# A change to a kernel

A Trainium2 kernel in raw Bass. Each change is traced through the code before it is run; then its result is given, and at the end why.

## The inputs

From the reference program:

~~~python
D_MODEL = 1024
BATCH = 1
SEQ = 1024
DEPTH = 1
DEC_BATCH = 1
DEC_SEQ = 256
PAST_LEN = 128
GRID_W = 64
D_MIX = D_MODEL
NA_HEADS = 8
NA_HEAD_DIM = D_MIX // 2 // NA_HEADS
NA_KH = 8
NA_KW = 16
DIFF_HEADS = 4
DIFF_HALF_DIM = D_MIX // 2 // DIFF_HEADS // 2
DIFF_V_DIM = 2 * DIFF_HALF_DIM
W_NA = NA_HEADS * NA_HEAD_DIM
W_DIFF = DIFF_HEADS * DIFF_V_DIM
D_IN = 3 * W_NA + 3 * W_DIFF
Q_BLOCK = 128
T5_BUCKETS = 32
T5_MAX_DIST = 128
N_EXPERTS = 16
CAPACITY_FACTOR = 2
D_EXPERT = 2816
EPS = 1e-6
kernel_name = 'hymba_na_diff_ec_encoder'
_drawn_inputs = setup_inputs
def setup_inputs(seed: int = 0) -> dict:
    key = jax.random.key(seed)
    ks = jax.random.split(key, 20)
    f32 = jnp.float32
    nrm = lambda k, shape, s: (jax.random.normal(k, shape, f32) * s)
    return {
        'x_prompt': nrm(ks[0], (BATCH, SEQ, D_MODEL), 1.0),
        'x_sample': nrm(ks[1], (DEC_BATCH, DEC_SEQ, D_MODEL), 1.0),
        'mix_norm_w': 1.0 + nrm(ks[2], (DEPTH, D_MODEL), 0.02),
        'w_in': nrm(ks[3], (DEPTH, D_MODEL, D_IN), D_MODEL ** -0.5),
        'na_rpb': nrm(ks[4], (DEPTH, NA_HEADS, 2 * NA_KH - 1, 2 * NA_KW - 1), 0.2),
        'na_norm_w': 1.0 + nrm(ks[5], (DEPTH, NA_HEAD_DIM), 0.02),
        't5_table': nrm(ks[6], (T5_BUCKETS, DIFF_HEADS), 0.2),
        'lambda_q1': nrm(ks[7], (DEPTH, DIFF_HALF_DIM), 0.1),
        'lambda_k1': nrm(ks[8], (DEPTH, DIFF_HALF_DIM), 0.1),
        'lambda_q2': nrm(ks[9], (DEPTH, DIFF_HALF_DIM), 0.1),
        'lambda_k2': nrm(ks[10], (DEPTH, DIFF_HALF_DIM), 0.1),
        'subln_w': 1.0 + nrm(ks[11], (DEPTH, DIFF_V_DIM), 0.02),
        'w_out': nrm(ks[12], (DEPTH, D_MIX, D_MODEL), D_MIX ** -0.5),
        'ffn_norm_w': 1.0 + nrm(ks[13], (DEPTH, D_MODEL), 0.02),
        'w_router': nrm(ks[14], (DEPTH, D_MODEL, N_EXPERTS), D_MODEL ** -0.5),
        'w_gate': nrm(ks[15], (DEPTH, N_EXPERTS, D_MODEL, D_EXPERT), D_MODEL ** -0.5),
        'w_up': nrm(ks[16], (DEPTH, N_EXPERTS, D_MODEL, D_EXPERT), D_MODEL ** -0.5),
        'w_down': nrm(ks[17], (DEPTH, N_EXPERTS, D_EXPERT, D_MODEL), D_EXPERT ** -0.5),
        'final_norm_w': 1.0 + nrm(ks[18], (D_MODEL,), 0.02),
    }
def setup_inputs(seed=0):
    import zlib
    import numpy as np
    out = dict(_drawn_inputs(seed))
    spreads = {}
    factors = {'na_norm_w': 3.61,
     'lambda_k1': 189.248,
     'lambda_q2': 6.619,
     'lambda_k2': 8.0,
     'subln_w': 5.106,
     'ffn_norm_w': 4.322,
     'final_norm_w': 24.401,
     'lambda_q1': 64.0}
    for name, (base, spread) in spreads.items():
        noise = np.random.default_rng([zlib.crc32(name.encode()), seed]).standard_normal(out[name].shape)
        drawn = base * np.exp(spread * noise) if base else spread * noise
        out[name] = __import__('jax').numpy.asarray(drawn.astype(out[name].dtype))
    for name, factor in factors.items():
        out[name] = (out[name] * factor).astype(out[name].dtype)
    return out
~~~

## The kernel

This version passes the check below. Parts that the changes do not touch are left out, as marked.

~~~python
import math
import numpy as np
import concourse.bass as bass
from concourse import mybir
from concourse.alu_op_type import AluOpType as ALU
F32 = mybir.dt.float32
F32R = mybir.dt.float32r
BF16 = mybir.dt.bfloat16
U32 = mybir.dt.uint32
ACT = mybir.ActivationFunctionType
AX_X = mybir.AxisListType.X
P = 128
D = 1024
KT = D // P
NPR, NSA = 1024, 256
T = NPR + NSA
TT = T // P
TPR = NPR // P
# ... lines 19 to 23 left out
NE, FF = 16, 2816
FT = FF // P
CP, CS = 2 * NPR // NE, 2 * NSA // NE
CT = CP + CS
EPS = 1e-6
SCALE = 0.125
# ... lines 30 to 83 left out
PAIRS = FT // 2
# ... lines 85 to 93 left out
LOADS, PIECES = expert_loads(), expert_pieces()
NLD, NPC, GU = len(LOADS), len(PIECES), 2 * PAIRS
HALF = (NPC - GU) // 2
PIECE_END = [max(k for k, p in enumerate(PIECES) if p[1] == ld) for ld in range(NLD)]
EVICTS = GU + KT
FIN_AT = {NPC - 6: (0, 1), NPC - 5: (2, 3), NPC - 4: (4, 5), NPC - 3: (6, 7), NPC - 2: (8, 9)}
LOWS_FIRST = (GU + 1, GU + 3, GU + 5, GU + HALF + 2, GU + HALF + 4)
PARTS = 5
# ... lines 102 to 110 left out
class Own:
    def __init__(self, eng, sem):
        self.eng, self.sem, self.n, self.base = eng, sem, 0, 0
    def __call__(self, ins):
        ins.then_inc(self.sem, 1)
        self.n += 1
    def wait(self):
        self.eng.wait_ge(self.sem, self.base + self.n)
    def loop(self, i, per):
        self.start, self.per, self.base, self.n = self.n, per, i * per, self.n
    def end(self, turns):
        assert self.n - self.start == self.per, (self.n - self.start, self.per)
        self.n, self.base = self.start + turns * self.per, 0
def build(nc, x_prompt, x_sample, mix_norm_w, w_in, na_rpb, na_norm_w, t5_table, lambda_q1,
# ... lines 125 to 130 left out
    G_d = nc.dram_tensor("bias_rows", (GW, NA_H * NDR, P + GW), F32).ap()
    F_d = nc.dram_tensor("t5_rows", (DF_H, 2 * NPR), F32).ap()
    Fs_d = nc.dram_tensor("t5_shifted", (DF_H, P, 2 * NPR + P), F32).ap()
# ... lines 134 to 139 stand in the diff
        return yp[t * P:(t + 1) * P, :] if t < TPR else ys[(t - TPR) * P:(t - TPR + 1) * P, :]
    def row_of_all(ap1d, n):
        return bass.AP(ap1d.tensor, ap1d.offset, [[0, P], [1, n]])
    K = 1024
    BASE = (nc.sbuf_base + 63) // 64 * 64
    top = [0]
    def at(name, shape, dt, off):
        size = int(np.prod(shape[1:])) * (2 if dt == BF16 else 4)
        top[0] = max(top[0], off + size)
        return nc.alloc_sbuf_tensor_at(name, list(shape), dt, offset=BASE + off)
    def after(name, shape, dt):
        off, size = place[0], int(np.prod(shape[1:])) * (2 if dt == BF16 else 4)
        place[0] += -(-size // 32) * 32
        return at(name, shape, dt, off)
# ... lines 154 to 159 left out
    V = at("V", [P, TT, 512], F32, 110 * K)
# ... lines 161 to 189 left out
    identf = after("identf", [P, P], F32)
# ... lines 191 to 230 left out
    one = at("one", [P, P], BF16, 77 * K + 896)
    g_rest = at("g_rest", [P, TT, NE], F32, 79 * K)
    place[0] = R0
    aff = after("aff", [P, TT, NE], F32)
# ... lines 235 to 244 stand in the diff
    wl = at("wl", [P, NCV, CVW], BF16, 32 * K)
    hx = at("hx", [P, FT, 2 * CT], F32R, 48 * K)
    hb = at("hb", [P, FT, CT], BF16, 76 * K)
    X = at("X", [P, KT, 2 * CT], F32R, 85 * K)
    Xb = at("Xb", [P, KT, CT], BF16, 95 * K)
    xe = at("xe", [P, D], F32, 98 * K)
# ... lines 251 to 257 stand in the diff
    gg = at("gg", [P, 2, CT], F32, 121 * K + 512)
# ... lines 259 to 265 stand in the diff
    S = nc.alloc_psum_tensor("S", [P, 2, 1024], F32)
    PT = nc.alloc_psum_tensor("PT", [P, 2, 512], F32)
    OG = nc.alloc_psum_tensor("OG", [P, 2, 512], F32)
    O, G = OG[:, 0, :], OG[:, 1, :]
    x_banks = [PT[:, 0, :], PT[:, 1, :], O, G]
    slots = [b[:, :, 0:2 * CT] for b in (S[:, 0, :].rearrange("p (m n) -> p m n", m=2),
# ... lines 272 to 279 stand in the diff
    rows_in = sem("rows_in")
    G_out, F_out, Fs_out = sem("G_out"), sem("F_out"), sem("Fs_out")
    dve_own, act_own, pool_own = sem("dve_own"), sem("act_own"), sem("pool_own")
# ... lines 283 to 312 left out
    aff_ps, cutoff_ps, chosen_ready, pos_ps = sem("aff_ps"), sem("cutoff_ps"), sem("chosen_ready"), sem("pos_ps")
    ng_ready = sem("ng_ready")
    wrt_in = sem("wrt_in")
# ... lines 316 to 321 stand in the diff
    up_added = sem("up_added")
    hidden_made, hidden_hi, hidden_ready, hidden_b = (sem("hidden_made"), sem("hidden_hi"),
                                                      sem("hidden_ready"), sem("hidden_b"))
    xturned, x_hi, x_split, x_b = sem("xturned"), sem("x_hi"), sem("x_split"), sem("x_b")
    ysum_ready, yturned, y_copied = sem("ysum_ready"), sem("yturned"), sem("y_copied")
# ... lines 327 to 363 left out
    with nc.Block() as block:
        @block.sync
        def _(sp):
# ... lines 367 to 459 left out
            for n in range(NE * NLD):
                if n >= NST:
                    sp.wait_ge(split, (n - NST) // NLD * NPC + PIECE_END[(n - NST) % NLD] + 1)
                sp.dma_start(load_dst(n), load_src(n)).then_inc(stage_in[n % NST], 16)
# ... lines 464 to 470 stand in the diff
                if t in (3, 7):
                    sp.wait_ge(split, (NE - 1) * NPC + PIECE_END[NLD - 3 + (t == 7)] + 1)
                sp.dma_start(fin[t][:, :], acc_d[t * P:(t + 1) * P, :]).then_inc(fin_in[t], 16)
# ... lines 474 to 482 left out
        def _(pe):
            def turn(f, blocks):
                if f >= 2:
                    pe.wait_ge(turned_copied, f - 1)
                for m, src in enumerate(blocks):
                    mm = pe.transpose(PT[0:src.shape[1], f % 2, m * P:(m + 1) * P], src, identf[:, :])
                mm.then_inc(turned, 1)
# ... lines 490 to 493 left out
            def v_tile(n, hi, lo, t):
# ... lines 495 to 500 left out
                for k in range(KT):
                    mm = three(S[:, n // 2 % 2, n % 2 * 512:n % 2 * 512 + cols], hT_h[:, k, tok], hT_l[:, k, tok],
                               hi[:, k, :], lo[:, k, :], k == 0, k == KT - 1)
                mm.then_inc(v_ready, 1)
            def project(j, c, k0, k1):
# ... lines 506 to 513 left out
                for k in range(k0, k1):
                    mm = three(out, w_h[i][:, k, :], w_l[i][:, k, :], hT_h[:, k, t0:t0 + ln], hT_l[:, k, t0:t0 + ln],
                               k == 0, k == KT - 1)
                if k1 == KT:
                    mm.then_inc(fill_ready, 1)
# ... lines 519 to 523 left out
            def scores(s):
# ... lines 525 to 537 left out
                for at_, key, ln in chunks:
                    kk = slice(k0 + key, k0 + key + ln)
                    for n, (a, b) in enumerate(((Qh, Kh), (Qh, Kl), (Ql, Kh))):
                        for hf in range(2):
                            rows = slice(64 * hf, 64 * hf + 64)
                            mm = pe.matmul(S[:, hf, at_:at_ + ln], a[rows, q], b[j % 2][rows, kk],
# ... lines 544 to 561 left out
            def values(s):
# ... lines 563 to 567 left out
                if s < NAS:
                    kt0, nk, _, _ = na_window(t)
                    nb = na_blocks(t)
                    for b in range(nb):
                        n = min(P, nk - b * P)
                        for hf in range(2):
                            mm = pe.matmul(O[64 * hf:64 * hf + 64, 0:P],
                                           V[0:n, kt0 + b, cols.start + 64 * hf:cols.start + 64 * hf + 64],
                                           PTs[0:n, hf * nb + b, :], start=(b == 0), stop=(b == nb - 1))
                else:
                    k0, nk = df_keys(t)
                    for b in range(nk // P):
                        mm = pe.matmul(O[:, 0:P], PTs[:, b, :], V[:, k0 // P + b, cols],
# ... lines 581 to 642 left out
            def y_turn(t):
                pe.wait_ge(y_in[t % 2], 32 * (t // 2 + 1))
                for c in range(2):
                    turn(wo_fill["y", t] + c, [yt[t % 2][:, b * P:(b + 1) * P] for b in range(4 * c, 4 * c + 4)])
            def wo_half(t, c):
# ... lines 648 to 654 left out
                for k in range(KT):
                    mm = three(S[:, t % 2, cols], yT_h[:, t % 2, k, :], yT_l[:, t % 2, k, :],
# ... lines 657 to 659 left out
            def router(t):
# ... lines 661 to 666 left out
                for k in range(KT):
                    mm = pe.matmul(G[:, 0:NE], h2T[:, k, :], wrt[:, k, :],
                                   start=(k == 0), stop=(k == KT - 1))
                mm.then_inc(logits_ready, 1)
            def aff_turn(t):
# ... lines 672 to 674 left out
                pe.transpose(O[0:NE, 256:256 + P], aff[:, t, :], identf[:, :]).then_inc(aff_ps, 1)
# ... lines 676 to 694 left out
            pe.transpose(S[:, 0, 0:48], least[:, :], identf[0:48, 0:48]).then_inc(cutoff_ps, 1)
# ... lines 696 to 700 left out
            for t0, t1 in ((0, TPR), (TPR, TT)):
                for t in range(t0, t1):
                    if t + 1 < t1:
                        count(ranks[:, :, t + 1:t1, :], one,
                              chosen[:, :, t, :].unsqueeze(2).to_broadcast([P, 2, t1 - t - 1, NE]))
                    mm = count(ranks[:, 1, t0:t1, :], one,
                               chosen[:, 0, t, :].unsqueeze(1).to_broadcast([P, t1 - t0, NE]), last=t == TT - 1)
            mm.then_inc(pos_ps, 1)
            def index_list(n):
                pe.wait_ge(onehot_ready, n)
                if n >= 3:
                    pe.wait_ge(y_copied, 4 * (n - 2))
                for t in range(TPR):
# ... lines 714 to 742 stand in the diff
                pe.matmul(out, w, x, start=first, stop=False, skip_group_check=True)
            def low(out, w, x, last):
                return pe.matmul(out[:, 0:CT], w, x, start=False, stop=last, skip_group_check=True)
            def gate_and_up(e, k0):
                for k in (k0, k0 + 1):
                    pe.wait_ge(rounded, e * NPC + k + 1)
                    if k >= 3:
                        pe.wait_ge((gate_added, up_added)[(k - 3) % 2], e * PAIRS + (k - 3) // 2 + 1)
                    elif e:
                        pe.wait_ge(ysum_ready, (e - 1) * KT + 2 * k + 4)
                    whk, out = piece_conv(wh, e * NPC + k), gu_slot(e, k)
                    for m in range(2):
                        for kt in range(KT):
                            high(out[:, m, :], whk[:, kt, m * P:(m + 1) * P], X[:, kt, :], kt == 0)
                for k in (k0, k0 + 1):
                    pe.wait_ge(split, e * NPC + k + 1)
                    wlk, out = piece_conv(wl, e * NPC + k), gu_slot(e, k)
                    for m in range(2):
                        for kt in range(KT):
                            mm = low(out[:, m, :], wlk[:, kt, m * P:(m + 1) * P], Xb[:, kt, :], kt == KT - 1)
                    mm.then_inc(pieces_done, 1)
            def down_highs(e, ks, cs, last):
                half_ = (ks[0] - GU) // HALF
                for k in ks:
                    f0, nf = PIECES[k][2:]
                    pe.wait_ge(rounded, e * NPC + k + 1)
# ... lines 769 to 771 left out
                    for c in cs:
                        d = 4 * half_ + c
                        if f0 == 0:
# ... lines 775 to 780 left out
                            if d >= 6:
                                pe.wait_ge(ysum_ready, e * KT + d - 5)
                        for f in range(nf):
                            mm = pe.matmul(down_bank(e, d), whk[:, f, c * P:(c + 1) * P], hx[:, f0 + f, :],
                                           start=(f0 + f == 0), stop=(last and f0 + f == FT - 1), skip_group_check=True)
                return mm
            def down_lows(e, ks, cs, last):
                half_ = (ks[0] - GU) // HALF
                for k in ks:
                    f0, nf = PIECES[k][2:]
                    pe.wait_ge(split, e * NPC + k + 1)
# ... lines 792 to 794 left out
                    for c in cs:
                        for f in range(nf):
                            mm = low(down_bank(e, 4 * half_ + c), wlk[:, f, c * P:(c + 1) * P], hb[:, f0 + f, :],
                                     last and f0 + f == FT - 1)
                    if cs[-1] == 3 and last:
                        mm.then_inc(pieces_done, 1)
            def down(e, ks, cs, lows_first=False):
                if lows_first:
                    down_lows(e, ks, cs, False)
                    mm = down_highs(e, ks, cs, True)
                    if cs[-1] == 3:
                        mm.then_inc(pieces_done, len(ks))
# ... lines 807 to 809 left out
            def next_x_turn(e, q):
                if q < 2:
                    pe.wait_ge(y_copied, 4 * e)
                else:
                    pe.wait_ge(x_split, 4 * (e + 1) + q - 1)
                x_turn(q, q % 2)
            for e in range(NE):
                pe.wait_ge(x_split, 4 * (e + 1))
                pe.wait_ge(x_b, 4 * (e + 1))
                for k in range(NPC):
                    if k < GU:
                        if k % 2:
                            gate_and_up(e, k - 1)
                    elif k == GU + HALF:
                        down(e, (k, k + 1), (0, 1))
                        down(e, (k, k + 1), (2, 3))
                    elif k == NPC - 1:
                        down(e, (k,), (0, 1))
                        down(e, (k,), (2, 3), lows_first=True)
                    elif k != GU + HALF + 1:
                        down(e, (k,), (0, 1, 2, 3), lows_first=k in LOWS_FIRST)
                    if k == 1 and e:
# ... lines 832 to 843 stand in the diff
                        next_x_turn(e, 2)
                        next_x_turn(e, 3)
                    if k == GU + HALF + 1:
                        for q in (0, 1):
                            pe.wait_ge(ysum_ready, e * KT + 2 * q + 2)
                            if e + 1 < NE:
# ... lines 850 to 860 stand in the diff
                act.wait_ge(va_in[w], 16)
                act.activation(va_h[w][:, :, :], va_st[w][:, :, :], ACT.Copy).then_inc(va_rounded, 1)
            def w_round(n, parts=(0, 1)):
                u = UNIT[n]
                act.wait_ge(w_in, 16 * (u + 1))
                if n[0] == "v":
                    if n[1] == 0:
                        act.wait_ge(fill_ready, CHUNKS * JOBS + 3)
                    elif n[1] == 3:
# ... lines 870 to 883 left out
                for m in parts:
                    k = slice(m * KT // 2, (m + 1) * KT // 2)
                    act.activation(dst[:, k, :], w_st[:, k, :], ACT.Copy).then_inc(w_rounded, 1)
            def wo_round(m):
                act.wait_ge(wo_in[m % 3], 16 * (m // 3 + 1))
                act.activation(wo_h[:, 2 * m:2 * m + 2, :], wo_st[m % 3][:, :, :], ACT.Copy).then_inc(wo_rounded, 1)
            def h_round(t):
                for c in range(2):
                    f = F_X + 2 * t + c
                    act.wait_ge(turned, f + 1)
                    act.activation(hT_h[:, 4 * c:4 * c + 4, t * P:(t + 1) * P],
                                   PT[:, f % 2, :].rearrange("p (k n) -> p k n", k=4),
                                   ACT.Copy).then_inc(turned_hi, 1)
# ... lines 897 to 915 left out
            def proj_round(j, c):
                i, t0, ln = CHUNK[c]
                act.wait_ge(fill_ready, CHUNKS * j + c + 1)
                act.activation((Kh[j % 2] if i else Qh)[:, t0:t0 + ln], OG[:, 1 if j else c % 2, 0:ln], ACT.Copy,
                               scale=(1.0 if i else SCALE)).then_inc(fill_hi, 1)
# ... lines 921 to 1001 left out
            def y_round(t):
                for c in range(2):
                    f = wo_fill["y", t] + c
                    act.wait_ge(turned, f + 1)
                    act.activation(yT_h[:, t % 2, 4 * c:4 * c + 4, :],
                                   PT[:, f % 2, :].rearrange("p (k n) -> p k n", k=4),
                                   ACT.Copy).then_inc(turned_hi, 1)
            y_round(0)
            for t in range(TT + 2):
# ... lines 1011 to 1018 left out
                if t >= 2:
                    u = t - 2
                    act.wait_ge(logits_neg, u + 1)
                    act.activation(eg[:, u % 2, :], lg[:, u % 2, :], ACT.Exp, scale=-1.0,
# ... lines 1023 to 1030 stand in the diff
                act.wait_ge(stage_in[n % NST], 16 * (n // NST + 1))
                if g >= NCV:
                    act.wait_ge(pieces_done, g - NCV + 1)
                act.activation(piece_conv(wh, g), piece_stage(g), ACT.Copy).then_inc(rounded, 1)
            def y_copy(e, q):
# ... lines 1036 to 1046 stand in the diff
                    act.wait_ge(fin_sq, t)
                act.activation(sq3[:, :], fin[t][:, :], ACT.Square, accum_out=ssx[:, t:t + 1]).then_inc(fin_sq, 1)
            def low_copies(e, j):
                if j < GU:
# ... lines 1051 to 1059 stand in the diff
            for q in range(4):
                x_round(q + 1, q, q)
            for e in range(NE):
                for k in range(NPC):
                    g, j = e * NPC + k, (k - 1) % NPC
# ... lines 1065 to 1067 left out
                    if g + NCV - 1 < NE * NPC:
                        p_round(g + NCV - 1)
                    if 1 <= k <= GU:
# ... lines 1071 to 1074 left out
                        else:
                            act.wait_ge(hidden_made, n)
                            act.activation(hx[:, j - 1:j + 1, 0:CT], hh[:, :, :], ACT.Copy).then_inc(hidden_hi, 1)
# ... lines 1078 to 1092 left out
            act.wait_ge(pieces_done, NE * NPC)
# ... lines 1094 to 1096 left out
            act.activation(sq3[:, :], xe[:, :], ACT.Square, accum_out=ssx[:, TT:TT + 1]).then_inc(rows_sq, 1)
        @block.vector
        def _(dve):
            own = Own(dve, dve_own)
            def t5_table_rows():
                for a, z, b in t5_runs():
                    dve.tensor_copy(t5_p[:, a:z], t5_s[:, b:b + 1].to_broadcast([DF_H, z - a]))
                dve.memset(t5_p[:, 2 * NPR - 1:2 * NPR], 0.0).then_inc(t5_ready, 1)
# ... lines 1105 to 1337 left out
            for t in range(TT + 2):
# ... lines 1339 to 1372 left out
                if t >= 2:
                    u = t - 2
                    dve.wait_ge(logits_ready, u + 1)
                    dve.tensor_tensor_reduce(lg[:, u % 2, :], G[:, 0:NE], zer[:, :],
                                             -1.0, BIG, ALU.add, ALU.min, nmax[:, u:u + 1]).then_inc(logits_neg, 1)
# ... lines 1378 to 1380 left out
                    dve.tensor_scalar(aff[:, u, :], eg[:, u % 2, :], rl1[:, u:u + 1], None,
                                      ALU.mult).then_inc(aff_ready, 1)
# ... lines 1383 to 1386 left out
                if t == TT:
                    dve.wait_ge(ng_ready, 1)
                    dve.wait_ge(aff_ready, TPR)
# ... lines 1390 to 1406 left out
            dve.tensor_copy(least[0:NE, :], cutoff[:, 0:1].to_broadcast([NE, P])).then_inc(cutoff_ready, 1)
            dve.wait_ge(cutoff_ps, 1)
            for t0, t1, e0 in ((0, TPR, 0), (TPR, TT, 32)):
                lim = S[:, 0, e0:e0 + NE].unsqueeze(1).to_broadcast([P, t1 - t0, NE])
                for m, op in enumerate((ALU.is_gt, ALU.is_equal)):
                    ins = dve.tensor_tensor(chosen[:, m, t0:t1, :], aff[:, t0:t1, :], lim, op)
            ins.then_inc(chosen_ready, 1)
            gate_parts(TPR, TT)
            dve.wait_ge(pos_ps, 1)
            dve.wait_ge(chosen_ready, 1)
            own(dve.scalar_tensor_tensor(places[:, :, :, :], chosen[:, :, :, :], -10000.0,
                                         S[:, 1, 0:2 * TT * NE].rearrange("p (m t e) -> p m t e", m=2, t=TT),
                                         ALU.mult, ALU.add))
            own.wait()
            own(dve.tensor_tensor(posm[:, :, 0:NE], places[:, 0, :, :], places[:, 1, :, :], ALU.min))
            own.wait()
            def onehots(n):
                c = job(n - 1)
                if not isinstance(n, int) or n > 1:
# ... lines 1426 to 1454 stand in the diff
            p_lows(0)
            p_lows(1)
# ... lines 1457 to 1460 left out
            def low_sums(e, j):
                if j < GU:
                    n = e * EVICTS + j + 1
                    hi, lo = gu_slot(e, j)[:, :, 0:CT], (glo, ulo)[j % 2][:, :, :]
                    dve.wait_ge(lows_copied, n)
                    if j % 2 == 0:
                        dve.tensor_tensor(gg[:, :, :], hi, lo, ALU.add).then_inc(gate_added, 1)
                    else:
                        dve.tensor_tensor(uu[:, :, :], hi, lo, ALU.add).then_inc(up_added, 1)
                        dve.wait_ge(up_added, e * PAIRS + j // 2 + 1)
                        dve.wait_ge(silu_done, e * PAIRS + j // 2 + 1)
                        if e or j // 2:
# ... lines 1473 to 1487 stand in the diff
                dve.wait_ge(fin_rstd, t + 1)
                dve.scalar_tensor_tensor(fin[t][:, :], fin[t][:, :], rsx[:, t:t + 1], fnb[:, :],
                                         ALU.mult, ALU.mult).then_inc(fin_ready, 1)
            def add_rows(q):
# ... lines 1492 to 1499 stand in the diff
                                         ALU.mult, ALU.add).then_inc(rows_added, 1)
            for e in range(NE):
                for k in range(NPC):
                    g, j = e * NPC + k, (k - 1) % NPC
                    if g:
                        low_sums(e if k else e - 1, j)
                    if g + NCV - 1 < NE * NPC:
# ... lines 1507 to 1509 left out
                    if k == GU + 4 and e + 2 < NE:
                        onehots(e + 3)
                    if k == GU + 2 and e + 1 < NE:
                        x_lows(4 * (e + 1) + 1, 0, 0)
                        x_lows(4 * (e + 1) + 2, 1, 1)
                    if k == GU + 5 and e + 1 < NE:
# ... lines 1516 to 1527 left out
            dve.tensor_tensor_reduce(yes[:, :], xes[:, :], xes[:, :], 1.0, 0.0, ALU.mult, ALU.add,
                                     ssx[0:CS, TT + 1:TT + 2]).then_inc(rows_sq_s, 1)
            dve.wait_ge(rows_rstd, 1)
            for rows, n in ((xe, P), (xes, CS)):
                c = TT + (n == CS)
                dve.scalar_tensor_tensor(rows[:, :], rows[:, :], rsx[0:n, c:c + 1], fnb[0:n, :],
                                         ALU.mult, ALU.mult).then_inc(rows_done, 1)
        @block.gpsimd
        def _(pool):
# ... lines 1537 to 1542 left out
            for up in range(2):
                own.wait()
                own(pool.iota(msk_w[GW * up:GW * up + GW, 0, :], [[1, GW]], base=0, channel_multiplier=-1,
                              allow_small_or_imprecise_dtypes=True))
            own.wait()
            own(pool.iota(msk_w[:, 1, :], [[1, GW]], base=0, channel_multiplier=0,
                          allow_small_or_imprecise_dtypes=True))
# ... lines 1550 to 1631 left out
            pool.dma_start(bass.AP(Fs_d.tensor, Fs_d.offset,
                                   [[2 * NPR + P + 1, P], [P * (2 * NPR + P), DF_H], [1, 2 * NPR]]),
                           F_d.unsqueeze(0).to_broadcast([P, DF_H, 2 * NPR])).then_inc(Fs_out, 16)
# ... lines 1635 to 1640 left out
            for t0, t1 in ((0, 4), (4, TPR), (TPR, TT)):
# ... lines 1642 to 1649 left out
            own(pool.memset(posm[:, :, NE:NE + 2], 0.0))
            own(pool.iota(iotaS[:, :], [[1, P]], base=-10000, channel_multiplier=0,
                          allow_small_or_imprecise_dtypes=True))
            own(pool.iota(NG[:, :, :, 0], [[P, TT], [0, NE + 2]], base=0, channel_multiplier=0,
# ... lines 1654 to 1659 stand in the diff
                               pattern=[[1, P]], channel_multiplier=-1).then_inc(ng_ready, 1)
            for t in range(TT):
                pool.wait_ge(ss2_ready, t + 1)
                rstd(TT + t, D, rs2_ready)
                pool.wait_ge(x2_ready, t + 1)
                pool.dma_start(acc_d[t * P:(t + 1) * P, :], x2t[:, :]).then_inc(x2_stored, 16)
                pool.wait_ge(h2_ready, t + 1)
                pool.dma_start(hn_d[t * P:(t + 1) * P, :], h2t[:, :]).then_inc(h2_stored, 16)
            pool.wait_ge(h2_stored, 16 * TT)
            pool.wait_ge(x2_stored, 16 * TT)
            def gather(n):
                pool.wait_ge(idx_ready, n)
                stand()
# ... lines 1673 to 1689 stand in the diff
                pool.tensor_copy(Xb[:, 2 * q:2 * q + 2, :],
                                 X[:, 2 * q:2 * q + 2, 0:CT].bitcast(F32)).then_inc(x_b, 1)
            gather(1)
            pool.sem_inc(gather_sent, 1)
            for q in range(4):
                x_bf16(q + 1, q)
            def scatter(e):
# ... lines 1697 to 1708 stand in the diff
                    pool.wait_ge(hidden_hi, e * PAIRS + b + 1)
                    pool.tensor_tensor(hx[:, f, CT:2 * CT], hh[:, :, :], hx[:, f, 0:CT].bitcast(F32),
                                       ALU.subtract).then_inc(hidden_ready, 1)
                    pool.tensor_copy(hb[:, f, :], hx[:, f, 0:CT].bitcast(F32)).then_inc(hidden_b, 1)
# ... lines 1713 to 1721 left out
            for g in FIN_AT.values():
                c = slice(g[0], g[-1] + 1)
                pool.wait_ge(fin_sq, g[-1] + 1)
                own(pool.tensor_scalar(rsx[:, c], ssx[:, c], 1.0 / D, EPS, ALU.mult, ALU.add))
# ... lines 1726 to 1765 left out
~~~

## The check

Each version is built for the chip and then run in the instruction-level simulator with its race detector on. The run must end, and the outputs must be finite and agree with the reference within bounds. A version can fail by a data race, a semaphore race, a deadlock, NaN or inf, wrong values, a read of memory that it has not written, or a refusal by the build. The simulator fills memory that was never written with NaN and refuses most reads of bytes that still belong to an earlier tile.

## Change 1, to the kernel above

~~~diff
--- before.py
+++ after.py
@@ -134,6 +134,8 @@
     y_d = nc.dram_tensor("mixed", (T, D), F32).ap()
     hn_d = nc.dram_tensor("ffn_in", (T, D), F32).ap()
     acc_d = nc.dram_tensor("residual", (T, D), F32).ap()
+    hn_chunks = hn_d.rearrange("t (c n) -> (t c) n", n=P)
+    acc_chunks = acc_d.rearrange("t (c n) -> (t c) n", n=P)
     def x_rows(t):
         return xp[t * P:(t + 1) * P, :] if t < TPR else xs[(t - TPR) * P:(t - TPR + 1) * P, :]
     def out_rows(t):
@@ -235,10 +237,13 @@
     posm = after("posm", [P, TT, NE + 2], F32)
     NG = after("NG", [P, TT, NE + 2, 8], BF16)
     iotaS = after("iotaS", [P, P], F32)
-    idx = after("idx", [P, 2, 2], U32)
+    idx = after("idx", [P, 2, 3], U32)
     gate = after("gate", [P, 2, 2], F32)
     oh = after("oh", [P, TPR, P], BF16)
     idx_out = after("idx_out", [P, 1], U32)
+    idx_acc = after("idx_acc", [P, 1], U32)
+    token = after("token", [P, 1], F32)
+    chunk = after("chunk", [P, 2], F32)
     assert place[0] <= 136 * K
     stg = at("stg", [P, NST, STW], F32, 136 * K)
     wh = at("wh", [P, NCV, CVW], F32R, 0)
@@ -251,7 +256,10 @@
     xes = at("xes", [CS, D], F32, 102 * K)
     ye = at("ye", [P, D], F32, 106 * K)
     yes = at("yes", [CS, D], F32, 110 * K)
-    yTe = at("yTe", [P, 4, CT], F32, 114 * K)
+    xsm = at("xsm", [P, 2, P], F32, 102 * K)
+    ysm = at("ysm", [P, 2, P], F32, 110 * K)
+    yTe = at("yTe", [P, 4, CP], F32, 114 * K)
+    yTs = at("yTs", [P, 4, CS], F32, 116 * K)
     ylo = at("ylo", [P, 4, CT], F32, 116 * K + 512)
     glo = at("glo", [P, 2, CT], F32, 119 * K)
     ulo = at("ulo", [P, 2, CT], F32, 120 * K + 256)
@@ -259,7 +267,7 @@
     sg = at("sg", [P, 2, CT], F32, 122 * K + 768)
     uu = at("uu", [P, 2, CT], F32, 124 * K)
     hh = at("hh", [P, 2, CT], F32, 125 * K + 256)
-    ohs = at("ohs", [P, 2, CS], BF16, 126 * K + 512)
+    ohs = at("ohs", [P, 2, P], BF16, 126 * K + 512)
     fin = [at(f"fin{t}", [P, D], F32, (136 + 4 * t + 4 * (t >= 3)) * K) for t in range(TT)]
     sq3 = at("sq3", [P, D], F32, 148 * K)
     fnb = at("fnb", [P, D], F32, R0)
@@ -272,8 +280,10 @@
                                          S[:, 1, :].rearrange("p (m n) -> p m n", m=2), OG)]
     def gu_slot(e, k):
         return slots[(2 * e + k) % 3]
+    def down_banks(e, d):
+        return gu_slot(e, (GU - 3, GU - 2, GU - 1, GU - 3)[d // 2])
     def down_bank(e, d):
-        return gu_slot(e, (GU - 3, GU - 2, GU - 1, GU - 3)[d // 2])[:, d % 2, :]
+        return down_banks(e, d)[:, d % 2, :]
     def sem(name):
         return nc.alloc_semaphore(name)
     const_dma, mix_in = sem("const_dma"), sem("mix_in")
@@ -316,6 +326,7 @@
     onehot_ready, idx_ps, idx_ready = sem("onehot_ready"), sem("idx_ps"), sem("idx_ready")
     gathered, scattered, scattered_s = sem("gathered"), sem("scattered"), sem("scattered_s")
     gathered_s, gather_sent = sem("gathered_s"), sem("gather_sent")
+    last_in = sem("last_in")
     stage_in = [sem(f"stage_in{s}") for s in range(NST)]
     rounded, split, pieces_done = sem("rounded"), sem("split"), sem("pieces_done")
     lows_copied, gate_added, silu_done = sem("lows_copied"), sem("gate_added"), sem("silu_done")
@@ -464,7 +475,7 @@
             sp.wait_ge(split, (NE - 1) * NPC + PIECE_END[NLD - 4] + 1)
             sp.wait_ge(idx_ps, NE)
             sp.wait_ge(scattered, 16 * (NE - 1))
-            sp.wait_ge(scattered_s, 16 * (NE - 1))
+            sp.wait_ge(scattered_s, 32 * (NE - 1))
             for t in range(TT):
                 if t == 2:
                     sp.dma_start(fnb[:, :], row_of_all(final_norm_w, D)).then_inc(fnb_in, 16)
@@ -714,29 +725,31 @@
                     pe.matmul(PT[:, 0, 0:PARTS], oh[:, t, :], NG[:, t, job(n - 1), 0:PARTS].rearrange("p a b -> p (a b)"),
                               start=(t == 0), stop=(t == TPR - 1))
                 for t in range(2):
-                    mm = pe.matmul(PT[0:CS, 0, 8:8 + PARTS], ohs[:, t, :],
+                    mm = pe.matmul(PT[:, 0, 8:8 + PARTS], ohs[:, t, :],
                                    NG[:, TPR + t, job(n - 1), 0:PARTS].rearrange("p a b -> p (a b)"),
                                    start=(t == 0), stop=(t == 1))
                 mm.then_inc(idx_ps, 1)
             def x_turn(q, b):
                 for m in range(2):
                     d = 2 * q + m
-                    pe.transpose(x_banks[b][:, m * CT:m * CT + CP], xe[:, d * P:(d + 1) * P], identf[:, :])
+                    mm = pe.transpose(x_banks[b][:, m * CP:(m + 1) * CP], xe[:, d * P:(d + 1) * P], identf[:, :])
+                if q % 2 == 0:
+                    mm = pe.transpose(x_banks[b][:, 2 * CP:2 * CP + 4 * CS], xsm[:, q // 2, :], identf[:, :])
+                mm.then_inc(xturned, 1)
+            def y_turn(e, q):
                 for m in range(2):
-                    d = 2 * q + m
-                    mm = pe.transpose(x_banks[b][:, m * CT + CP:(m + 1) * CT], xes[:, d * P:(d + 1) * P],
-                                      identf[0:CS, 0:CS])
-                mm.then_inc(xturned, 1)
-            def y_turn(q):
-                for m in range(2):
-                    pe.transpose(PT[:, q % 2, m * P:(m + 1) * P], yTe[:, (2 * q + m) % 4, 0:CP], identf[:, :])
-                for m in range(2):
-                    mm = pe.transpose(PT[0:CS, q % 2, 256 + m * P:256 + (m + 1) * P],
-                                      yTe[:, (2 * q + m) % 4, CP:CT], identf[:, :])
+                    mm = pe.transpose(PT[:, q % 2, m * P:(m + 1) * P], yTe[:, (2 * q + m) % 4, :], identf[:, :])
+                if e == NE - 1:
+                    for m in range(2):
+                        mm = pe.transpose(PT[0:CS, q % 2, 256 + m * P:256 + (m + 1) * P],
+                                          yTs[:, (2 * q + m) % 4, :], identf[:, :])
+                elif q % 2:
+                    mm = pe.transpose(PT[:, 1, 2 * CP:2 * CP + 4 * CS], yTs[:, :, :].rearrange("p c n -> p (c n)"),
+                                      identf[:, :])
                 mm.then_inc(yturned, 1)
             index_list(1)
             pe.wait_ge(gathered, 16)
-            pe.wait_ge(gathered_s, 16)
+            pe.wait_ge(gathered_s, 32)
             for q in range(4):
                 x_turn(q, q)
             def high(out, w, x, first):
@@ -832,12 +845,12 @@
                         for q in (2, 3):
                             pe.wait_ge(ysum_ready, (e - 1) * KT + 2 * q + 2)
                             pe.wait_ge(y_copied, 4 * (e - 1) + q - 1)
-                            y_turn(q)
+                            y_turn(e - 1, q)
                     if k == 9 and e + 1 < NE:
                         index_list(e + 2)
                     if k == GU and e + 1 < NE:
                         pe.wait_ge(gathered, (e + 2) * 16)
-                        pe.wait_ge(gathered_s, (e + 2) * 16)
+                        pe.wait_ge(gathered_s, (e + 2) * 32)
                         next_x_turn(e, 0)
                         next_x_turn(e, 1)
                     if k == GU + 3 and e + 1 < NE:
@@ -850,11 +863,11 @@
                                 pe.wait_ge(x_split, 4 * (e + 1) + q + 3)
                             else:
                                 pe.wait_ge(y_copied, 4 * e)
-                            y_turn(q)
+                            y_turn(e, q)
             for q in (2, 3):
                 pe.wait_ge(ysum_ready, (NE - 1) * KT + 2 * q + 2)
                 pe.wait_ge(rows_added, q - 1)
-                y_turn(q)
+                y_turn(NE - 1, q)
         @block.scalar
         def _(act):
             def va_round(w):
@@ -1023,8 +1036,11 @@
                                    bias=nmax[:, u:u + 1], accum_out=lsum[:, 0, u, 0:1]).then_inc(logits_exp, 1)
             def x_round(n, q, b):
                 act.wait_ge(xturned, n)
-                act.activation(X[:, 2 * q:2 * q + 2, 0:CT],
-                               x_banks[b][:, 0:2 * CT].rearrange("p (k n) -> p k n", k=2),
+                if q % 2 == 0:
+                    act.activation(X[:, 2 * q:2 * q + 4, CP:CT],
+                                   x_banks[b][:, 2 * CP:2 * CP + 4 * CS].rearrange("p (k n) -> p k n", k=4), ACT.Copy)
+                act.activation(X[:, 2 * q:2 * q + 2, 0:CP],
+                               x_banks[b][:, 0:2 * CP].rearrange("p (k n) -> p k n", k=2),
                                ACT.Copy).then_inc(x_hi, 1)
             def p_round(g):
                 n = piece_load(g)
@@ -1036,11 +1052,12 @@
                 act.wait_ge(yturned, 4 * e + q + 1)
                 if q == 0 and e:
                     act.wait_ge(scattered, 16 * e)
-                    act.wait_ge(scattered_s, 16 * e)
+                    act.wait_ge(scattered_s, 32 * e)
+                if q % 2:
+                    act.activation(ysm[:, q // 2, :], PT[:, 1, 2 * CP:2 * CP + 4 * CS], ACT.Copy,
+                                   scale=gate[:, e % 2, 1:2])
                 act.activation(ye[:, 256 * q:256 * q + 256], PT[:, q % 2, 0:256], ACT.Copy,
-                               scale=gate[:, e % 2, 0:1])
-                act.activation(yes[:, 256 * q:256 * q + 256], PT[0:CS, q % 2, 256:512], ACT.Copy,
-                               scale=gate[0:CS, e % 2, 1:2]).then_inc(y_copied, 1)
+                               scale=gate[:, e % 2, 0:1]).then_inc(y_copied, 1)
             def fin_square(t):
                 act.wait_ge(fin_in[t], 16)
                 if t >= 1:
@@ -1051,9 +1068,9 @@
                     act.activation((glo, ulo)[j % 2][:, :, :], gu_slot(e, j)[:, :, CT:2 * CT],
                                    ACT.Copy).then_inc(lows_copied, 1)
                 elif j in (GU + HALF - 1, NPC - 1):
-                    for c in range(4):
-                        act.activation(ylo[:, c, :], down_bank(e, 4 * (j == NPC - 1) + c)[:, CT:2 * CT],
-                                       ACT.Copy).then_inc(lows_copied, 1)
+                    for c in (0, 2):
+                        act.activation(ylo[:, c:c + 2, :], down_banks(e, 4 * (j == NPC - 1) + c)[:, :, CT:2 * CT],
+                                       ACT.Copy).then_inc(lows_copied, 2)
             act.wait_ge(mixed_ready, TT)
             for g in range(NCV - 1):
                 p_round(g)
@@ -1426,29 +1443,41 @@
                     dve.wait_ge(idx_ps, n - 1)
                 dve.tensor_tensor(oh[:, :, :], iotaS[:, :].unsqueeze(1).to_broadcast([P, TPR, P]),
                                    posm[:, 0:TPR, c].to_broadcast([P, TPR, P]), ALU.is_equal)
-                dve.tensor_tensor(ohs[:, :, :], iotaS[:, 0:CS].unsqueeze(1).to_broadcast([P, 2, CS]),
-                                   posm[:, TPR:TT, c].to_broadcast([P, 2, CS]), ALU.is_equal).then_inc(onehot_ready, 1)
+                for t in range(2):
+                    ins = dve.tensor_tensor(ohs[:, t, :].rearrange("p (c n) -> p c n", c=4),
+                                            iotaS[:, 0:CS].unsqueeze(1).to_broadcast([P, 4, CS]),
+                                            posm[:, TPR + t, c].unsqueeze(1).to_broadcast([P, 4, CS]), ALU.is_equal)
+                ins.then_inc(onehot_ready, 1)
             def index_sum(n):
                 c = (n - 1) % 2
                 dve.wait_ge(idx_ps, n)
                 if n >= 3:
                     dve.wait_ge(scattered, 16 * (n - 2))
-                    dve.wait_ge(scattered_s, 16 * (n - 2))
+                    dve.wait_ge(scattered_s, 32 * (n - 2))
                 dve.tensor_scalar(idx[:, c, 0:1], PT[:, 0, 0:1], PT[:, 0, 1:2], None, ALU.add)
                 dve.tensor_reduce(gate[:, c, 0:1], PT[:, 0, 2:PARTS], AX_X, ALU.add)
                 if n == NE:
-                    dve.tensor_scalar(idx_out[0:CS, :], PT[0:CS, 0, 8:9], PT[0:CS, 0, 9:10], -float(NPR), ALU.add, ALU.add)
-                dve.tensor_scalar(idx[0:CS, c, 1:2], PT[0:CS, 0, 8:9], PT[0:CS, 0, 9:10], None, ALU.add)
-                dve.tensor_reduce(gate[0:CS, c, 1:2], PT[0:CS, 0, 10:8 + PARTS], AX_X, ALU.add).then_inc(idx_ready, 1)
+                    own(dve.tensor_scalar(token[0:CS, :], PT[0:CS, 0, 8:9], PT[0:CS, 0, 9:10], 1.0 / KT, ALU.add, ALU.mult))
+                    own.wait()
+                    dve.tensor_scalar(idx_acc[0:CS, :], token[0:CS, :], 0.0, None, ALU.add)
+                    dve.tensor_scalar(idx_out[0:CS, :], token[0:CS, :], -float(NPR), None, ALU.add)
+                for m in range(2):
+                    dve.tensor_scalar(idx[:, c, 1 + m:2 + m], PT[:, 0, 8:9], PT[:, 0, 9:10], chunk[:, m:m + 1],
+                                      ALU.add, ALU.add)
+                dve.tensor_reduce(gate[:, c, 1:2], PT[:, 0, 10:8 + PARTS], AX_X, ALU.add).then_inc(idx_ready, 1)
             def p_lows(g):
                 dve.wait_ge(rounded, g + 1)
                 dve.tensor_tensor(piece_conv(wl, g), piece_stage(g), piece_conv(wh, g).bitcast(F32),
                                   ALU.subtract).then_inc(split, 1)
             def x_lows(n, q, b):
                 dve.wait_ge(x_hi, n)
-                dve.tensor_tensor(X[:, 2 * q:2 * q + 2, CT:2 * CT],
-                                  x_banks[b][:, 0:2 * CT].rearrange("p (k n) -> p k n", k=2),
-                                  X[:, 2 * q:2 * q + 2, 0:CT].bitcast(F32), ALU.subtract).then_inc(x_split, 1)
+                if q % 2 == 0:
+                    dve.tensor_tensor(X[:, 2 * q:2 * q + 4, CT + CP:2 * CT],
+                                      x_banks[b][:, 2 * CP:2 * CP + 4 * CS].rearrange("p (k n) -> p k n", k=4),
+                                      X[:, 2 * q:2 * q + 4, CP:CT].bitcast(F32), ALU.subtract)
+                dve.tensor_tensor(X[:, 2 * q:2 * q + 2, CT:CT + CP],
+                                  x_banks[b][:, 0:2 * CP].rearrange("p (k n) -> p k n", k=2),
+                                  X[:, 2 * q:2 * q + 2, 0:CP].bitcast(F32), ALU.subtract).then_inc(x_split, 1)
             onehots(1)
             index_sum(1)
             dve.wait_ge(gather_sent, 1)
@@ -1473,15 +1502,17 @@
                             dve.wait_ge(hidden_ready, e * PAIRS + j // 2)
                         dve.tensor_tensor(hh[:, :, :], sg[:, :, :], uu[:, :, :], ALU.mult).then_inc(hidden_made, 1)
                 elif j in (GU + HALF - 1, NPC - 1):
-                    for c in range(4):
+                    for c in (0, 2):
                         d = 4 * (j == NPC - 1) + c
-                        dve.wait_ge(lows_copied, e * EVICTS + GU + d + 1)
+                        dve.wait_ge(lows_copied, e * EVICTS + GU + d + 2)
                         if d == 0 and e:
                             dve.wait_ge(yturned, 4 * e)
                         if d == 4:
                             dve.wait_ge(yturned, 4 * e + 2)
-                        dve.tensor_tensor(yTe[:, c, :], down_bank(e, d)[:, 0:CT], ylo[:, c, :],
-                                          ALU.add).then_inc(ysum_ready, 1)
+                        both = down_banks(e, d)
+                        dve.tensor_tensor(yTe[:, c:c + 2, :], both[:, :, 0:CP], ylo[:, c:c + 2, 0:CP], ALU.add)
+                        dve.tensor_tensor(yTs[:, c:c + 2, :], both[:, :, CP:CT], ylo[:, c:c + 2, CP:CT],
+                                          ALU.add).then_inc(ysum_ready, 2)
             def fin_norm(t):
                 if t == 0:
                     dve.wait_ge(fnb_in, 16)
@@ -1492,8 +1523,7 @@
                 cols, c = slice(256 * q, 256 * q + 256), (NE - 1) % 2
                 dve.wait_ge(yturned, 4 * (NE - 1) + q + 1)
                 if q == 0:
-                    dve.wait_ge(gathered, 16 * (NE + 1))
-                    dve.wait_ge(gathered_s, 16 * (NE + 1))
+                    dve.wait_ge(last_in, 32)
                 dve.scalar_tensor_tensor(xe[:, cols], PT[:, q % 2, 0:256], gate[:, c, 0:1], xe[:, cols],
                                          ALU.mult, ALU.add)
                 dve.scalar_tensor_tensor(xes[:, cols], PT[0:CS, q % 2, 256:512], gate[0:CS, c, 1:2], xes[:, cols],
@@ -1654,6 +1684,16 @@
                           allow_small_or_imprecise_dtypes=True))
             own(pool.iota(NG[:, :, :, 1], [[0, TT], [0, NE + 2]], base=0, channel_multiplier=1,
                           allow_small_or_imprecise_dtypes=True))
+            own.wait()
+            own(pool.iota(NG[:, TPR:TT, :, 0], [[KT * P, TT - TPR], [0, NE + 2]], base=KT * NPR, channel_multiplier=0,
+                          allow_small_or_imprecise_dtypes=True))
+            own(pool.iota(NG[:, TPR:TT, :, 1], [[0, TT - TPR], [0, NE + 2]], base=0, channel_multiplier=KT,
+                          allow_small_or_imprecise_dtypes=True))
+            for c in range(4):
+                for m in range(2):
+                    own.wait()
+                    own(pool.memset(chunk[CS * c:CS * c + CS, m:m + 1], float(4 * m + c)))
+            own.wait()
             own(pool.memset(NG[:, :, NE:NE + 2, 2:PARTS], 0.0))
             own.wait()
             pool.affine_select(out=tri[:, :], in_=tri[:, :], compare_op=ALU.is_gt, fill=0.0, base=0,
@@ -1673,17 +1713,19 @@
                 c = (n - 1) % 2
                 pool.indirect_dma_start(xe[:, :], None, hn_d,
                                         bass.IndirectOffsetOnAxis(ap=idx[:, c, 0:1], axis=0)).then_inc(gathered, 16)
-                pool.indirect_dma_start(xes[:, :], None, hn_d,
-                                        bass.IndirectOffsetOnAxis(ap=idx[0:CS, c, 1:2], axis=0)).then_inc(gathered_s, 16)
+                for m in range(2):
+                    pool.indirect_dma_start(xsm[:, m, :], None, hn_chunks,
+                                            bass.IndirectOffsetOnAxis(ap=idx[:, c, 1 + m:2 + m], axis=0)
+                                            ).then_inc(gathered_s, 16)
             def last_rows():
                 pool.wait_ge(scattered, 16 * (NE - 1))
-                pool.wait_ge(scattered_s, 16 * (NE - 1))
+                pool.wait_ge(scattered_s, 32 * (NE - 1))
                 stand()
                 c = (NE - 1) % 2
                 pool.indirect_dma_start(xe[:, :], None, acc_d,
-                                        bass.IndirectOffsetOnAxis(ap=idx[:, c, 0:1], axis=0)).then_inc(gathered, 16)
+                                        bass.IndirectOffsetOnAxis(ap=idx[:, c, 0:1], axis=0)).then_inc(last_in, 16)
                 pool.indirect_dma_start(xes[:, :], None, acc_d,
-                                        bass.IndirectOffsetOnAxis(ap=idx[0:CS, c, 1:2], axis=0)).then_inc(gathered_s, 16)
+                                        bass.IndirectOffsetOnAxis(ap=idx_acc[0:CS, 0:1], axis=0)).then_inc(last_in, 16)
             def x_bf16(n, q):
                 pool.wait_ge(x_hi, n)
                 stand()
@@ -1697,12 +1739,13 @@
                 pool.wait_ge(y_copied, 4 * e + 4)
                 if e:
                     pool.wait_ge(scattered, 16 * e)
-                    pool.wait_ge(scattered_s, 16 * e)
+                    pool.wait_ge(scattered_s, 32 * e)
                 stand()
                 pool.indirect_dma_start(acc_d, bass.IndirectOffsetOnAxis(ap=idx[:, e % 2, 0:1], axis=0), ye[:, :], None,
                                         compute_op=ALU.add).then_inc(scattered, 16)
-                pool.indirect_dma_start(acc_d, bass.IndirectOffsetOnAxis(ap=idx[0:CS, e % 2, 1:2], axis=0), yes[:, :],
-                                        None, compute_op=ALU.add).then_inc(scattered_s, 16)
+                for m in range(2):
+                    pool.indirect_dma_start(acc_chunks, bass.IndirectOffsetOnAxis(ap=idx[:, e % 2, 1 + m:2 + m], axis=0),
+                                            ysm[:, m, :], None, compute_op=ALU.add).then_inc(scattered_s, 16)
             for e in range(NE):
                 for b in range(PAIRS):
                     f = slice(2 * b, 2 * b + 2)
~~~

### Trace

1. Hunks in order.
- DRAM views `hn_chunks`, `acc_chunks`: shape (T·8, 128).
- `idx` grows to [P,2,3]; `idx_acc`, `token`, `chunk` are new.
- `xsm` lies at 102K over `xes`, and `ysm` at 110K over `yes`. `yTe` narrows to CP and `yTs` is new at 116K. `ohs` widens to P columns.
- `down_banks` returns both banks of a slot.
- `last_in` is new; `scattered_s` and `gathered_s` now count 32 per expert.
- PE: `index_list` writes PT[:,0,8:13] on 128 partitions. `x_turn` and `y_turn` move the sample rows as one [128,128] block.
- ACT: `x_round`, `y_copy` and `low_copies` (pair copies, increment 2).
- DVE: `onehots`, `index_sum`, `x_lows`, paired sums, and `add_rows` on `last_in`.
- Pool: two iotas, eight memsets, two chunk gathers, two chunk scatters, `last_rows`.

2. Chunk indices. CS=32, KT=8. For sample tiles, `NG[...,0]` is 8192 and 9216, and `NG[...,1]` is 8p up to 1016. Is bf16 exact for these? 9216 = 9·1024 and 1016 = 127·8 fit eight significant bits. The sum is 8·token; `chunk[CS*c...]` adds 4m+c. The largest is 9216+1016+7 = 10239, the last row of the 10240-row view. In bounds.

3. One-hot. Is `posm[:, TPR + t, c].unsqueeze(1)` the right rank? `NG[:, t, job(n - 1), 0:PARTS].rearrange("p a b -> p (a b)")` shows that `job` keeps a dimension, so the operand is [P,1], then [P,1,1], broadcast to [P,4,32]. Column 32c+n of `ohs` matches position n. Partition 32c+n of PT therefore holds token n and its gate, replicated for four c. All 128 partitions of idx and gate columns 1 and up are written.

4. Index matmuls. The start of the second group clears has_written bits over PT bank 0. The first group has already finished and its data stay, as the Trainium skill on PSUM states. `index_sum` reads one PSUM tensor, a PSUM pointer scalar and an SBUF pointer scalar, all F32. The skill says pointer scalars do not count against the one-PSUM-tensor limit, and two of them must share a dtype. Legal.

5. Who writes `chunk` before DVE reads it? Pool memsets are followed by `own.wait()`, then the NG memset, another wait, then `affine_select(...).then_inc(ng_ready, 1)`. DVE executes `dve.wait_ge(ng_ready, 1)` at t == TT, before `index_sum(1)`. Ordered. The iota overwrites of NG follow an `own.wait()` as well.

6. Space. From R0: aff 640, posm 736 padded, NG 2880, iotaS 512, idx 32, gate 32, oh 2048, idx_out 32, total 6912. The three new tensors add 96, total 7008. The assert needs R0 ≤ 136K − 7008; R0 is left out. `idx` at 24 bytes still pads to 32. fnb covers the first 4096 bytes, while idx begins at 4768, so late reads of idx, gate and idx_acc survive. `chunk` is written earlier than oh and idx_out, beside NG. Whether bytes near R0+6976 are free then depends on omitted placements; this remains a residual risk. `ohs` ends at 127K; whether it reaches R0 is likewise not shown. Fixed spots: yTe ends 116K, yTs ends 116K+512, where ylo starts.

7. Gather. Partition 32c+n of `xsm[:, m, :]` is chunk 4m+c. The transpose puts it in columns 32c+n; `x_round` at q=0 writes X[:,0:4,CP:CT] and at q=2 writes X[:,4:8,CP:CT]. The mapping is right. Bank columns reach 384 of 512. Does q=1 miss its sample columns? They were written at q=0, and the Pool copy for q=1 waits on a later `x_hi`. Is X still read by expert e? x turns come at k=GU, after every `gate_and_up` on PE. For PT0, q=2 waits `x_split` 4(e+1)+1, whose increment is on the second of two DVE subtractions; that queue is FIFO. The first q=2 uses bank O and reads the same columns.

8. xsm reuse. Gather(e+2) waits idx_ready e+2, which follows `index_list(e + 2)` at k=9, after the x turns of expert e. Fine. Gather(1) waits on idx_ready, both stores and all earlier PE work.

9. Low copies and sums. Increments of 2 give lows_copied GU+2, +4, +6, +8; DVE waits GU+d+2 for d=0,2,4,6. Met exactly. Do PE waits on odd values break? `ysum_ready >= e*KT + d - 5` at d=6 needs 1, and 2 arrives after both banks were read. Next expert k=0,1,2 wait 4, 6, 8; with GU=22 their slots match pairs (2,3), (4,5), (6,7). Can a pair copy read a bank in use by PE? `pieces_done` is raised only after `cs[-1] == 3`, so both pairs are finished. The overview says compute semaphores increment by 1; the Bass notes say they can. A larger step is not described as refused, which leaves a small doubt.

10. ylo and yTs reuse. `y_turn(e, 1)` waits ysum e·8+4 before PE ends piece NPC-1, so ACT's second ylo writes come after DVE reads. DVE's d=4 waits yturned 4e+2, after q=1 read all four yTs chunks; d=0 waits 4e. At q=3 yTs holds chunks 4 to 7.

11. y_copy. For q odd, ysm[:, q//2] reads PT1 columns 256:384, which `y_turn` wrote for q odd when e < NE-1. The ysm copy precedes the ye copy, whose y_copied increment frees PT1. q=3 waits for y_copied +2, so the q=1 readers are done. ysm is rewritten only after `scattered_s` 32e.

12. Scatters. Do m=0 and m=1 touch the same DRAM bytes unordered? Indices 8·token+c and 8·token+4+c are disjoint and unique within each DMA, so the accumulate warning does not apply. Prompt rows lie below 8192 chunks. Both DMAs raise one semaphore, but each wait asks for 32 per expert. Waits in SP, ACT, DVE and Pool are converted: 32·(NE-1) at the end, 32·(n-2) in `index_sum`. `gathered_s` waits 32 first, then (e+2)·32.

13. Last expert. `token` is 8·token/8, exact; `own.wait()` separates it from its readers. `idx_acc` is written before the idx_ready increment, and Pool consumed idx_ready NE before `last_rows`. `xes` then overwrites xsm after scattered NE-1, which implies the earlier PE reads. `last_in` collects both DMAs at 32. `y_turn(NE-1, q)` writes PT[0:CS, ..., 256:512] from yTs, which `add_rows` reads with gate[0:CS]. y_copy's new layout does not apply there. `yes` as scratch follows the completed ysm scatters.

14. Weighing. No printed line yields a fault. The riskiest new access is the pair of accumulating scatters into `acc_chunks`, closed by the disjoint `float(4 * m + c)` offsets and the 32-count waits. Residual doubt: the early write of `chunk` in an arena whose neighbours are left out, which would be a data race. The forecast is a pass.

Verdict before the run: it passes the check (chance of passing: 80 in 100).

### Result

The version passed the check. It also gave the right result on a Trainium2 chip.

## Why change 1 passed

A near version failed with a data race:

~~~text
RaceCondition: Serialization hazard (Pool instruction with Q7 core 2 writing SBUF partitions 32-47 then Pool instruction with Q7 core 0 writing SBUF partitions 32-47): the earlier instruction is Pool instruction #156 and engine Pool is only synchronized with Pool instructions through #154 when the current instruction issues; two Q7 cores both reading, or both writing, the same 16 SBUF partitions at the same time can corrupt data and hang the Pool engine (seen on trn2 hardware). Make the Pool engine wait for the earlier instruction's completion before it issues the current one.
Earlier instruction:
[cut]
~~~

From that version to this one:

~~~diff
--- before.py
+++ after.py
@@ -1692,5 +1692,7 @@
             for c in range(4):
                 for m in range(2):
+                    own.wait()
                     own(pool.memset(chunk[CS * c:CS * c + CS, m:m + 1], float(4 * m + c)))
+            own.wait()
             own(pool.memset(NG[:, :, NE:NE + 2, 2:PARTS], 0.0))
             own.wait()
~~~

The easiest place to break was Pool setup. The change adds sample `pool.iota(NG[:, TPR:TT, :, 1], ...)`, which starts at partition 0, and then memsets of `chunk[CS * c:CS * c + CS, m:m + 1]`, which start at 0, 32, 64 and 96. Q7 cores are counted from the start partition. Partitions 32-47 therefore belong to core 2 in the iota and to core 0 in the c=1 memset.

The near version had no `own.wait()` before each chunk memset, nor one before the NG memset. Its message gives exactly core 2 then core 0 on 32-47, with Pool synchronized only through #154 when #156 was the earlier instruction. The likely pair is the second sample iota and the first memset at partition 32; the later instruction is cut.

The passing version has `own.wait()` inside the loop and once after it. The wait after it also covers the step from start 96 (core 0) back to start 0 (core 6) on partitions 96-111; removing that one alone is not run. The two sample iotas share start 0, so each core keeps its own partitions. The deciding rule, that two cores both writing the same 16 partitions need a completion wait even for different bytes, comes from the message. The GPSIMD page gives only the related read-after-write case.

The trace in hindsight. Steps 2, 3, 11 and 12 carried the forecast: in-range, disjoint chunk indices and the 32-per-expert counts. Step 5 quoted the `own.wait()` after the memsets, not the ones inside the loop that remove the reported pair, and used it only for the order of chunk before DVE and NG rewrites; the changing start partition and the Q7 cores were not examined, so the sharpest risk was missed and step 14 named the scatters as riskiest. Step 6 left open whether chunk's early write at R0+6976 meets a neighbour, and whether R0 fits the assert; the result settles both for this version, and also step 9's doubt about increments of 2. Step 9 rested partly on left-out lines around `low_copies`, step 3 on an inferred rank from `job`.

To carry over. When a change adds Pool compute instructions whose operands start at different partitions, check for a completion wait or an explicit drain between each pair that both read, or both write, shared partitions onto which their cores map differently, even when the bytes are disjoint.
